# A change to a kernel

A Trainium2 kernel in raw Bass. Each change is traced through the code before it is run; then its result is given, and at the end why.

## The inputs

From the reference program:

~~~python
D_MODEL = 1024
BATCH = 1
SEQ = 256
DEPTH = 1
NORM_EPS = 1e-6
N_MOD = 6
MLA_HEADS = 8
MLA_Q_LORA = 768
MLA_KV_LORA = 256
MLA_NOPE = 64
MLA_ROPE = 32
MLA_QK = MLA_NOPE + MLA_ROPE
MLA_VDIM = 64
MLA_WIDTH = MLA_HEADS * MLA_VDIM
ROPE_THETA = 10000.0
ATTN_QBLOCK = 128
MOBA_HEADS = 8
MOBA_HDIM = 64
MOBA_WIDTH = MOBA_HEADS * MOBA_HDIM
MOBA_BLOCK = 256
MOBA_TOPK = 3
MOBA_QBLOCK = 32
D_MIX = MLA_WIDTH + MOBA_WIDTH
IN_WIDTHS = (MLA_Q_LORA, MLA_KV_LORA, MLA_ROPE, MOBA_WIDTH, MOBA_WIDTH, MOBA_WIDTH)
D_IN = sum(IN_WIDTHS)
REL_BUCKETS = 32
REL_MAX_DIST = 1024
PEER_NKEYS = 128
PEER_EXPERTS = PEER_NKEYS * PEER_NKEYS
PEER_HEADS = 8
PEER_TOPK = 16
PEER_DKEY = 128
PEER_HALF = PEER_DKEY // 2
PEER_TBLOCK = 128
kernel_name = "hymba_mla_moba_peer_adaln_layer"
_drawn_inputs = setup_inputs
def setup_inputs(seed: int = 0) -> dict:
    key = jax.random.key(seed)
    ks = jax.random.split(key, 20)
    f32 = jnp.float32
    def nrm(k, shape, scale):
        return jax.random.normal(k, shape, f32) * scale
    def gain(k, shape):
        return 1.0 + 0.02 * jax.random.normal(k, shape, f32)
    L, D = DEPTH, D_MODEL
    offset = jax.random.randint(ks[2], (BATCH, 1), 0, 1024, dtype=jnp.int32)
    return {
        "x": nrm(ks[0], (BATCH, SEQ, D), 1.0),
        "c": nrm(ks[1], (BATCH, D), 1.0),
        "positions": (jnp.arange(SEQ, dtype=jnp.int32)[None, :] + offset).astype(jnp.int32),
        "w_ada": nrm(ks[3], (L, D, N_MOD * D), 0.5 * D ** -0.5),
        "b_ada": nrm(ks[4], (L, N_MOD * D), 0.02),
        "g_mix": gain(ks[5], (L, D)),
        "w_in": nrm(ks[6], (L, D, D_IN), D ** -0.5),
        "g_qa": gain(ks[7], (L, MLA_Q_LORA)),
        "w_uq": nrm(ks[8], (L, MLA_Q_LORA, MLA_HEADS * MLA_QK), MLA_Q_LORA ** -0.5),
        "g_kva": gain(ks[9], (L, MLA_KV_LORA)),
        "w_ukv": nrm(ks[10], (L, MLA_KV_LORA, MLA_HEADS * (MLA_NOPE + MLA_VDIM)), MLA_KV_LORA ** -0.5),
        "rel_bias": nrm(ks[11], (REL_BUCKETS, MOBA_HEADS), 0.5),
        "w_out": nrm(ks[12], (L, D_MIX, D), D_MIX ** -0.5),
        "g_ffn": gain(ks[13], (L, D)),
        "w_pq": nrm(ks[14], (L, D, PEER_HEADS * PEER_DKEY), D ** -0.5),
        "peer_keys": nrm(ks[15], (L, PEER_HEADS, 2, PEER_NKEYS, PEER_HALF), PEER_HALF ** -0.5),
        "peer_u": nrm(ks[16], (L, PEER_EXPERTS, D), D ** -0.5),
        "peer_v": nrm(ks[17], (L, PEER_EXPERTS, D), PEER_HEADS ** -0.5),
        "g_final": gain(ks[18], (D,)),
    }
def setup_inputs(seed=0):
    import zlib
    import numpy as np
    out = dict(_drawn_inputs(seed))
    spreads = {}
    factors = {'b_ada': 3.813, 'g_mix': 8.0, 'g_qa': 8.0, 'g_kva': 8.0, 'g_ffn': 6.344, 'g_final': 2.914}
    for name, (base, spread) in spreads.items():
        noise = np.random.default_rng([zlib.crc32(name.encode()), seed]).standard_normal(out[name].shape)
        drawn = base * np.exp(spread * noise) if base else spread * noise
        out[name] = __import__('jax').numpy.asarray(drawn.astype(out[name].dtype))
    for name, factor in factors.items():
        out[name] = (out[name] * factor).astype(out[name].dtype)
    return out
~~~

## The kernel

This version passes the check below. Parts that the changes do not touch are left out, as marked.

~~~python
from contextlib import ExitStack
import numpy as np
import concourse.bass as bass
from concourse import mybir
F32 = mybir.dt.float32
F32R = mybir.dt.float32r
BF16 = mybir.dt.bfloat16
I32 = mybir.dt.int32
U32 = mybir.dt.uint32
ALU = mybir.AluOpType
ACT = mybir.ActivationFunctionType
AX = mybir.AxisListType
P = 128
T = 256
TT = T // P
D = 1024
KD = D // P
EPS = 1e-6
Q_LORA, KV_LORA = 768, 256
CQ, CKV = Q_LORA // P, KV_LORA // P
HEADS = 8
# ... lines 22 to 24 left out
PAIRS = HEADS // 2
NKEYS = 128
PH = 8
TOPK = 16
GT = 8
GROUPS = T // GT
# ... lines 31 to 36 left out
SH_A, SC_A, GT_A, SH_F, SC_F, GT_F = (KD * i for i in range(6))
ADA = 6 * KD
ADA_FIRST = 2 * KD
V_B, V_GMIX, V_GQA, V_GKVA, V_GFFN = 0, 48, 56, 62, 64
V_INV, V_SGN, V_EPS = 72, 73, 74
NVEC = 76
# ... lines 43 to 50 left out
TILES = ([("cq", i) for i in range(CQ)] + [("ckv", i) for i in range(CKV)] + [("kr", 0), ("kr", 1)]
         + [("mq", i) for i in range(PAIRS)] + [("mk", i) for i in range(PAIRS)]
         + [("mv", i) for i in range(TT)]
# ... lines 54 to 59 stand in the diff
    return TILES.index((kind, i))
def dve_reads(n):
    return sum(kind in DVE_READS for kind, _ in TILES[:n + 1])
def act_reads(n):
    return sum(kind in ACT_READS for kind, _ in TILES[:n + 1])
def build(nc, consts, vecs, c_row, positions, xT, w_ada, w_in, w_uq, w_ukv, rel, w_out, w_pq, keys, u_tab, v_tab,
          g_final, out):
    base = (nc.sbuf_base + 63) // 64 * 64
    def place(name, at, shape, dt=F32):
# ... lines 69 to 78 stand in the diff
    QR = place("QR", 2048, [P, HEADS, T])
    OT = place("OT", 4096, [P, KD, T])
    OTL = place("OTL", 4096, [P, KD, T], F32R)
    RT = place("RT", 4096, [P, 2, T])
    W_OP = place("W_OP", 6144, [P, KD + PH, D])
    W_OPL = place("W_OPL", 6144, [P, KD + PH, D], F32R)
    W_OPH = place("W_OPH", 28672, [P, 2, D], F32R)
    KEYS = place("KEYS", 24576, [P, PH, 2 * NKEYS])
    SC = place("SC", 28672, [P, TT * PH, 2, NKEYS])
# ... lines 88 to 96 left out
    AIU = place("AIU", 25600, [P, 2, TT * PH, TOPK], U32)
    AIF = place("AIF", 26112, [P, 2, TT * PH, TOPK])
    EQ = place("EQ", 26880, [P, 4, TOPK, TOPK])
    GSUM = place("GSUM", 27904, [P, TT * PH])
# ... lines 101 to 106 stand in the diff
    WH = place("WH", 34816, [P, 2, T], F32R)
    WL = place("WL", 35328, [P, 2, T], F32R)
    QM = place("QM", 36864, [P, HEADS, T])
    H2H = place("H2H", 36864, [P, KD, T], F32R)
    X1 = place("X1", 36864, [P, TT, D])
    KM = place("KM", 38912, [P, PAIRS, T])
    KN = place("KN", 39936, [P, PAIRS, T])
    H2L = place("H2L", 38912, [P, KD, T], F32R)
# ... lines 115 to 119 left out
    GTOK = place("GTOK", 40960, [P, TT * PH, TOPK])
    ITOK = place("ITOK", 41216, [P, 2, TT * PH, TOPK])
    RANKED = place("RANKED", 41728, [P, 3, T])
    J16 = place("J16", 42496, [P, TT, P], BF16)
    ID16 = place("ID16", 42624, [P, P], BF16)
# ... lines 125 to 130 stand in the diff
    HI = place("HI", 47104, [P, 2, D], F32R)
    OHJ = place("OHJ", 47104, [P, 2, GT, P])
    AWAY = place("AWAY", 49152, [P, 2, GT, P])
    SQ = place("SQ", 49152, [P, KD, T])
    PT = place("PT", 49152, [P, 2, 2, 2, P])
    LO = place("LO", 49152, [P, 2, D], F32R)
# ... lines 137 to 140 left out
    RSTD = place("RSTD", 51968, [P, T])
    CONST = place("CONST", 52224, [P, 512])
    IDENT, IOTA, MASK = CONST[:, 0:128], CONST[:, 128:256], CONST[:, 256:512]
    ONES = place("ONES", 52736, [P, P])
    VEC = place("VEC", 52864, [P, NVEC])
    MOD = place("MOD", 52952, [P, ADA])
    GAIN1 = place("GAIN1", 53000, [P, KD])
    GAIN2 = place("GAIN2", 53008, [P, KD])
    NMAX = place("NMAX", 53040, [P, 2, 2])
    SUM = place("SUM", 53048, [P, 2, 2])
    REC = place("REC", 53056, [P, 2, 2])
    SSQ = place("SSQ", 53064, [P, 3, TT])
    ANG = CQT
    with ExitStack() as ctx:
        PS = ctx.enter_context(nc.psum_tensor("PS", [P, 8, 512], F32))
# ... lines 156 to 172 stand in the diff
        s_y, s_x1, s_h2, s_h2h, s_h2l = (sem(n) for n in ("s_y", "s_x1", "s_h2", "s_h2h", "s_h2l"))
        s_q, s_qc, s_k, s_sc = (sem(n) for n in ("s_q", "s_qc", "s_k", "s_sc"))
        s_uh, s_ul, s_umm, s_gelu = (sem(n) for n in ("s_uh", "s_ul", "s_umm", "s_gelu"))
        s_tk, s_held, s_best, s_gexp, s_ranks, s_rt, s_ranked = (
            sem(n) for n in ("s_tk", "s_held", "s_best", "s_gexp", "s_ranks", "s_rt", "s_ranked"))
        s_diag, s_gtb, s_x1t, s_x1c, s_gtbc = (sem(n) for n in ("s_diag", "s_gtb", "s_x1t", "s_x1c", "s_gtbc"))
        s_z16, s_z, s_away, s_ohi, s_ohj, s_gmm, s_gated = (
            sem(n) for n in ("s_z16", "s_z", "s_away", "s_ohi", "s_ohj", "s_gmm", "s_gated"))
        s_vh, s_vl, s_vmm = sem("s_vh"), sem("s_vl"), sem("s_vmm")
        s_e1, s_e2, s_e3, s_e4, s_e5 = (sem(f"s_e{i}") for i in range(1, 6))
# ... lines 183 to 189 stand in the diff
            def load_ada(c):
                if c >= 4:
                    sp.wait_ge(s_ada, c - 3)
                sp.dma_start(RING[:, c % 4, :], w_ada[c]).then_inc(s_ring[c % 4], 16)
            def load_in(i):
                a, b = WIN_SPLIT[i], WIN_SPLIT[i + 1]
                sp.dma_start(W_IN[:, a:b].rearrange("p c k n -> p (c k n)"),
                             w_in[:, a * D:b * D]).then_inc(s_win[i], 16)
            for c in range(4):
                load_ada(c)
            sp.dma_start(XT[:], xT).then_inc(s_x, 16)
            sp.dma_start(VEC[:], vecs).then_inc(s_vec, 16)
            sp.dma_start(CONST[:], consts).then_inc(s_const, 16)
# ... lines 203 to 221 stand in the diff
            sp.dma_start(KEYS[:], keys).then_inc(s_keys, 16)
            for j in range(4):
                sp.wait_ge(s_ada, ADA - 3 + j)
                sp.dma_start(RING[:, j, :], u_tab[j]).then_inc(s_ring[j], 16)
            with sp.Fori(1, BLOCKS // 4) as i:
                for j in range(4):
                    sp.wait_ge(s_ul, i * 4 + j - 3)
                    sp.dma_start(RING[:, j, :], u_tab[bass.ds(i * 4 + j, 1)].rearrange("o p d -> (o p) d"))\
                      .then_inc(s_ring[j], 16)
            for j in range(4):
                sp.wait_ge(s_ul, BLOCKS - 3 + j)
                sp.dma_start(RING[:, j, :], v_tab[j]).then_inc(s_ring[j], 16)
            sp.wait_ge(s_umm, BLOCKS)
            sp.dma_start(GFB[:], g_final.partition_broadcast(P)).then_inc(s_gf, 16)
            with sp.Fori(1, BLOCKS // 4) as i:
                for j in range(4):
                    sp.wait_ge(s_vl, i * 4 + j - 3)
                    sp.dma_start(RING[:, j, :], v_tab[bass.ds(i * 4 + j, 1)].rearrange("o p d -> (o p) d"))\
                      .then_inc(s_ring[j], 16)
            for tt in range(TT):
                sp.wait_ge(s_e5, tt + 1)
                sp.dma_start(out[tt * P:(tt + 1) * P, :], EPI[:, tt, 0, :]).then_inc(s_out, 16)
            sp.wait_ge(s_out, 16 * TT)
        @block.gpsimd
        def _(pool):
            nc.gpsimd.memset(ONES[:], 1.0).then_inc(s_ones, 1)
            nc.gpsimd.memset(QM[:], 0.0).then_inc(s_zero, 1)
            pool.wait_ge(s_tile, 4)
# ... lines 250 to 252 left out
        def _(act):
            act.wait_ge(s_c, 16)
            nc.scalar.activation(SILU[:], SILU[:], ACT.Silu).then_inc(s_silu, 1)
# ... lines 256 to 278 stand in the diff
                    act.wait_ge(s_zero if kind == "mq" else s_zeroq, 1)
                    nc.scalar.copy(to[0:64, 2 * i, :], PS[0:64, bank, 0:T])
                    nc.scalar.copy(to[64:128, 2 * i + 1, :], PS[64:128, bank, 0:T]).then_inc(s_aread, 1)
                elif kind in ("mk", "kn"):
# ... lines 283 to 293 stand in the diff
                    act.wait_ge(s_y, c - 1)
                elif c >= KD + 2:
                    act.wait_ge(s_q, c - KD - 1)
                nc.scalar.copy(W_OPH[:, c % 2, :], W_OP[:, c, :]).then_inc(s_wh, 1)
            N = len(UNITS)
            for step in range(N + 3):
                if step < N:
# ... lines 301 to 305 left out
                    for j in range(2):
                        ins = nc.scalar.activation(PR[:, b, j, 0:W], S[:, b, j, 0:W], ACT.Exp,
                                                   bias=NMAX[:, b, j:j + 1], accum_out=SUM[:, b, j:j + 1])
# ... lines 309 to 318 left out
                if step >= 3:
# ... lines 320 to 323 left out
                    nc.scalar.copy(OT[64:128, g, qt * P:(qt + 1) * P], PS[64:128, b, P:2 * P]).then_inc(s_ot, 1)
                    if qt == TT - 1:
                        act.wait_ge(s_ot, u + 1)
                        nc.scalar.copy(OTH[:, g, :], OT[:, g, :]).then_inc(s_oth, 1)
                if step in (N, N + 1):
                    act.wait_ge(s_tile, len(TILES))
                    high(step - N)
            for d in range(KD):
# ... lines 332 to 349 stand in the diff
                    act.wait_ge(s_umm, at + j - 1)
                nc.scalar.copy(HI[:, j % 2, :], RING[:, j, :]).then_inc(s_uh, 1)
# ... lines 352 to 358 stand in the diff
                    u_step(j, i * 4)
            act.wait_ge(s_best, 1)
            nc.scalar.activation(GTOK[:], GTOK[:], ACT.Exp).then_inc(s_gexp, 1)
# ... lines 362 to 379 left out
            for b in range(4):
                act.wait_ge(s_x1t, b + 1)
                nc.scalar.copy(X1[:, b // 2, (b % 2) * 512:(b % 2 + 1) * 512], PS[:, b, :]).then_inc(s_x1c, 1)
# ... lines 383 to 390 left out
            def v_step(j, at, first=False):
                act.wait_ge(s_ring[j], at * 4 + ((ADA + BLOCKS) * 4 + 16))
# ... lines 393 to 396 left out
                nc.scalar.copy(HI[:, j % 2, :], RING[:, j, :]).then_inc(s_vh, 1)
# ... lines 398 to 406 left out
            for tt in range(TT):
                act.wait_ge(s_e2, tt + 1)
                nc.scalar.activation(EPI[:, tt, 0, :], EPI[:, tt, 1, :], ACT.Square,
                                     accum_out=SSQ[:, 0, tt:tt + 1]).then_inc(s_e3, 1)
            act.wait_ge(s_e3, TT)
            nc.scalar.activation(SSQ[:, 1, :], SSQ[:, 0, :], ACT.Sqrt, bias=VEC[:, V_EPS:V_EPS + 1],
                                 scale=1.0 / D).then_inc(s_e4, 1)
        @block.vector
        def _(dve):
            V = nc.vector
            done = [0]
            def step(ins):
# ... lines 419 to 438 stand in the diff
            step(V.tensor_scalar(ANG[:, 0, :], ANG[:, 1, :], VEC[:, V_INV:V_INV + 1], None, ALU.mult))
            step(V.tensor_scalar(ANG[:, 1, :], ANG[:, 0, :], 1.0 / TWO_PI, ROUND, ALU.mult, ALU.add))
            step(V.tensor_scalar(ANG[:, 1, :], ANG[:, 1, :], ROUND, None, ALU.subtract))
            for c in (C1, C2, C3):
                step(V.scalar_tensor_tensor(out=ANG[:, 0, :], in0=ANG[:, 1, :], scalar=-c, in1=ANG[:, 0, :],
                                            op0=ALU.mult, op1=ALU.add))
            step(V.tensor_scalar(ANG[:, 1, :], ANG[:, 0, :], PI_IN, -PI_IN, ALU.min, ALU.max))
# ... lines 446 to 463 stand in the diff
                dve.wait_ge(s_tile, n + 2)
                dve.wait_ge(s_rope, 1 + rotated[0])
                V.tensor_tensor(RT[:, 0, :], a, COS[:], ALU.mult).then_inc(s_dread, 1)
                V.tensor_tensor(RT[:, 1, :], b, SIN[:], ALU.mult).then_inc(s_dread, 1)
                dve.wait_ge(s_dread, dve_reads(n + 1))
                if i is None:
                    V.tensor_tensor(KR[:], RT[:, 0, :], RT[:, 1, :], ALU.add).then_inc(s_rope, 1)
                else:
                    for h in range(4):
                        r = slice(32 * h, 32 * h + 32)
# ... lines 474 to 509 stand in the diff
                V.tensor_tensor(W_OPL[:, c, :], W_OP[:, c, :], W_OPH[:, c % 2, :].bitcast(F32), ALU.subtract)\
                 .then_inc(s_wl, 1)
            def attention_low(g):
                dve.wait_ge(s_oth, g + 1)
                V.tensor_tensor(OTL[:, g, :], OT[:, g, :], OTH[:, g, :].bitcast(F32), ALU.subtract).then_inc(s_otl, 1)
# ... lines 515 to 520 stand in the diff
                    W = P * (qt + 1)
                    dve.wait_ge(s_s, u + 1)
                    if u >= 2:
                        dve.wait_ge(s_p, u - 1)
                    if g == PAIRS and qt == 0:
                        dve.wait_ge(s_bias, 16)
                        V.tensor_tensor(BT[:], BT[:], MASK.unsqueeze(1).broadcast_to([P, HEADS, T]), ALU.add)\
                         .then_inc(s_mask, 1)
                        dve.wait_ge(s_mask, 1)
                    if g < PAIRS:
                        V.scalar_tensor_tensor(out=S[:, b, :, 0:W],
# ... lines 532 to 534 left out
                                               op0=ALU.mult, op1=ALU.add).then_inc(s_sm, 1)
                    else:
                        h = 2 * (g - PAIRS)
                        V.scalar_tensor_tensor(out=S[:, b, :, 0:W],
                                               in0=PS[:, 4 + b, 0:2 * W].rearrange("p (j k) -> p j k", j=2),
                                               scalar=MOBA_SCALE, in1=BT[:, h:h + 2, T - W:T],
                                               op0=ALU.mult, op1=ALU.add).then_inc(s_sm, 1)
                    dve.wait_ge(s_sm, u + 1)
                    V.tensor_reduce(NMAX[:, b, :], S[:, b, :, 0:W], AX.X, ALU.max, negate=True).then_inc(s_nm, 1)
                if at >= 1:
                    u, b = at - 1, (at - 1) % 2
                    W = P * (UNITS[u][1] + 1)
                    dve.wait_ge(s_p, u + 1)
                    step(V.reciprocal(REC[:, b, :], SUM[:, b, :]))
# ... lines 549 to 554 stand in the diff
            low_part(1)
            for d in range(KD):
                dve.wait_ge(s_y, d + 1)
                V.scalar_tensor_tensor(out=XT[:, d, :], in0=PS[:, d % 4, 0:T],
# ... lines 559 to 568 stand in the diff
                dve.wait_ge(s_uh, at + j + 1)
                V.tensor_tensor(LO[:, j % 2, :], RING[:, j, :], HI[:, j % 2, :].bitcast(F32), ALU.subtract)\
                 .then_inc(s_ul, 1)
# ... lines 572 to 578 stand in the diff
                    ins.then_inc(s_tk, 1)
                    count[0] += 1
                def settled(steps):
# ... lines 582 to 587 stand in the diff
                    if n % 2 == 0:
                        settled(1)
# ... lines 590 to 689 left out
            def onehot_j(j, g):
# ... lines 691 to 693 left out
                V.scalar_tensor_tensor(out=OHJ[:, j], in0=PS[:, 2 * j:2 * j + 2, :].rearrange("p b (t i) -> p (b t) i", i=P),
                                       scalar=0.0, in1=RANKED[:, 0, bass.ds(g * GT, GT)].unsqueeze(2).broadcast_to([P, GT, P]),
                                       op0=ALU.is_equal, op1=ALU.mult).then_inc(s_ohj, 1)
# ... lines 697 to 712 left out
            def v_low(j, at):
# ... lines 714 to 716 left out
                V.tensor_tensor(WL[:, j % 2, :], AG[:, bass.ds(at + j, 1), :].rearrange("p o t -> p (o t)"),
                                WH[:, j % 2, :].bitcast(F32), ALU.subtract).then_inc(s_e1, 1)
# ... lines 719 to 724 left out
            for tt in range(TT):
                step(V.tensor_tensor(EPI[:, tt, 0, :], PS[:, 2 * tt:2 * tt + 2, :].rearrange("p a b -> p (a b)"), GTB[:],
                                     ALU.mult))
                V.tensor_tensor(EPI[:, tt, 1, :], EPI[:, tt, 0, :], X1[:, tt, :], ALU.add).then_inc(s_e2, 1)
# ... lines 729 to 731 left out
            for tt in range(TT):
                V.scalar_tensor_tensor(out=EPI[:, tt, 0, :], in0=EPI[:, tt, 1, :], scalar=SSQ[:, 2, tt:tt + 1],
                                       in1=GFB[:], op0=ALU.mult, op1=ALU.mult).then_inc(s_e5, 1)
        @block.tensor
        def _(pe):
            mm = nc.tensor.matmul
            def sum_squares(bank, first, count):
                for k in range(count):
                    ins = mm(PS[:, bank, 0:T], ONES[:], SQ[:, first + k, :], start=(k == 0), stop=(k == count - 1))
                ins.then_inc(s_ssq, 1)
# ... lines 742 to 781 stand in the diff
                    sum_squares(5, CQ, CKV)
            N = len(UNITS)
            pe.wait_ge(s_aread, act_reads(len(TILES) - 1))
            pe.wait_ge(s_rope, 4)
# ... lines 786 to 825 left out
            def in_parts(o, c, hi_ready, hi, lo_ready, lo):
                wh = W_OPH[:, c % 2, :].rearrange("p (k n) -> p k n", k=KD)
                wl = W_OPL[:, c, :].rearrange("p (k n) -> p k n", k=KD)
# ... lines 829 to 833 left out
                for k in range(KD):
                    if c % KD == 0:
                        pe.wait_ge(lo_ready, k + 1)
                    mm(o, wh[:, k, :], lo[:, k, :], start=False, stop=False)
                pe.wait_ge(s_wl, c + 1)
# ... lines 839 to 851 stand in the diff
                    pe.wait_ge(s_qc, h - 3)
                in_parts(PS[:, h % 4, 0:T], KD + h, s_h2h, H2H, s_h2l, H2L).then_inc(s_q, 1)
            pe.wait_ge(s_keys, 16)
            pe.wait_ge(s_root, 4)
            for n in range(TT * PH):
                tt, h = n // PH, n % PH
                pe.wait_ge(s_qc, h + 1 if tt == 0 else PH)
                if n >= 4:
                    pe.wait_ge(s_sc, n - 3)
                mm(PS[:, 4 + n % 4, 0:T], QP[:, h, tt * P:(tt + 1) * P], KEYS[:, h, :], start=True, stop=True).then_inc(s_k, 1)
            pe.wait_ge(s_h2l, KD)
            def u_block(j, at, first=False):
# ... lines 864 to 866 left out
                hi = HI[:, j % 2, :].rearrange("p (k e) -> p k e", k=KD)
                lo = LO[:, j % 2, :].rearrange("p (k e) -> p k e", k=KD)
# ... lines 869 to 924 left out
            for tt in range(TT):
                first, last = tt * GROUPS // TT, (tt + 1) * GROUPS // TT
# ... lines 927 to 964 left out
def kernel(x, c, positions, w_ada, b_ada, g_mix, w_in, g_qa, w_uq, g_kva, w_ukv, rel_bias, w_out, g_ffn, w_pq,
# ... lines 966 to 969 left out
    A = np.asarray
# ... lines 971 to 983 left out
    for at, v in ((V_B, A(b_ada)[0]), (V_GMIX, A(g_mix)[0]), (V_GQA, A(g_qa)[0]),
                  (V_GKVA, A(g_kva)[0]), (V_GFFN, A(g_ffn)[0])):
# ... lines 986 to 1005 left out
    kn = A(w_ukv)[0][:, (heads + np.arange(64)).ravel()]
# ... lines 1007 to 1010 left out
    rel = f(A(rel_bias)[t5_bucket(distance)].transpose(0, 2, 1))
# ... lines 1012 to 1031 left out
~~~

## The check

Each version is built for the chip and then run in the instruction-level simulator with its race detector on. The run must end, and the outputs must be finite and agree with the reference within bounds. A version can fail by a data race, a semaphore race, a deadlock, NaN or inf, wrong values, a read of memory that it has not written, or a refusal by the build. The simulator fills memory that was never written with NaN and refuses most reads of bytes that still belong to an earlier tile.

## Change 1, to the kernel above

~~~diff
--- before.py
+++ after.py
@@ -54,6 +54,17 @@
          + [("qn", i) for i in range(PAIRS)] + [("qr", i) for i in range(4)]
          + [("kn", i) for i in range(PAIRS)] + [("v", i) for i in range(TT)])
 Z_TILES = TILES.index(("qn", 0))
+Z_CHUNKS, UQ_CHUNKS = 22, 8
+CHUNKS = Z_CHUNKS + UQ_CHUNKS + 2
+def last_chunk(n):
+    kind, i = TILES[n]
+    if kind == "mv":
+        return Z_CHUNKS - 1
+    if kind in ("qn", "qr"):
+        return Z_CHUNKS + i + (PAIRS if kind == "qr" else 0)
+    if kind in ("kn", "v"):
+        return CHUNKS - 2 + (kind == "v")
+    return n
 DVE_READS = ("cq", "ckv", "kr", "qr")
 ACT_READS = ("mq", "mk", "mv", "qn", "kn", "v")
 def tile_no(kind, i=0):
@@ -69,10 +80,13 @@
         return nc.alloc_sbuf_tensor_at(name, shape, dt, offset=base + 4 * at)
     AG = place("AG", 0, [P, BLOCKS, T])
     W_IN = place("W_IN", 0, [P, 22, KD, P])
-    W_MV = W_IN[:, 18:22].rearrange("p c k n -> p (c k n)").rearrange("p (k n) -> p k n", k=KD)
     W_UQ = place("W_UQ", 22528, [P, 8, CQ, P])
-    W_UKV = place("W_UKV", 28672, [P, 4, CKV, P])
-    W_UV = place("W_UV", 29696, [P, CKV, 512])
+    W_UKV = place("W_UKV", 28672, [P, 2, D])
+    W_INL = place("W_INL", 0, [P, Z_CHUNKS, D], F32R)
+    W_UQL = place("W_UQL", 22528, [P, UQ_CHUNKS, CQ * P], F32R)
+    W_UKVL = place("W_UKVL", 28672, [P, 2, D], F32R)
+    CQH = place("CQH", 6144, [P, CQ + CKV, T], F32R)
+    RSTD2 = place("RSTD2", 31744, [P, T])
     SILU = place("SILU", 30720, [P, D])
     BT = place("BT", 22528, [P, HEADS, T])
     QN = place("QN", 0, [P, HEADS, T])
@@ -101,6 +115,7 @@
     GREC = place("GREC", 27920, [P, TT * PH])
     XT = place("XT", 32768, [P, KD, T])
     HT = place("HT", 34816, [P, KD, T])
+    HTL = place("HTL", 34816, [P, KD, T], F32R)
     OTH = place("OTH", 34816, [P, KD, T], F32R)
     OHI = place("OHI", 34816, [P, 2, GT, P])
     DIAG = place("DIAG", 34816, [P, KD, P])
@@ -125,6 +140,10 @@
     ONE16 = place("ONE16", 42688, [P, P], BF16)
     NI16 = place("NI16", 42752, [P, P], BF16)
     RING = place("RING", 43008, [P, 4, D])
+    HTH = place("HTH", 43008, [P, KD, T], F32R)
+    WZH = place("WZH", 45056, [P, 2, D], F32R)
+    WUH = place("WUH", 49152, [P, 2, D], F32R)
+    CQL = place("CQL", 47104, [P, CQ + CKV, T], F32R)
     CQT = place("CQT", 47104, [P, CQ + CKV, T])
     S = place("S", 47104, [P, 2, 2, T])
     PR = place("PR", 48128, [P, 2, 2, T])
@@ -156,17 +175,18 @@
         def sem(name):
             return ctx.enter_context(nc.semaphore(name))
         s_const, s_vec, s_pos, s_x, s_bias = (sem(n) for n in ("s_const", "s_vec", "s_pos", "s_x", "s_bias"))
-        s_win = [sem(f"s_win{i}") for i in range(5)]
+        s_win = [sem(f"s_win{i}") for i in range(6)]
         s_wuq, s_wukv, s_wout, s_wpq, s_keys = (sem(n) for n in ("s_wuq", "s_wukv", "s_wout", "s_wpq", "s_keys"))
         s_ring = [sem(f"s_ring{j}") for j in range(4)]
         s_gf, s_out = sem("s_gf"), sem("s_out")
         s_ones, s_zero, s_zeroq = sem("s_ones"), sem("s_zero"), sem("s_zeroq")
         s_c, s_silu = sem("s_c"), sem("s_silu")
         s_sq, s_ssq, s_root, s_rstd = sem("s_sq"), sem("s_ssq"), sem("s_root"), sem("s_rstd")
-        s_ada, s_modc, s_h = sem("s_ada"), sem("s_modc"), sem("s_h")
+        s_ada, s_xn, s_gain, s_h = sem("s_ada"), sem("s_xn"), sem("s_gain"), sem("s_h")
         s_ang, s_trig = sem("s_ang"), sem("s_trig")
+        s_zh, s_zl, s_mv, s_hh, s_hl = (sem(n) for n in ("s_zh", "s_zl", "s_mv", "s_hh", "s_hl"))
         s_tile, s_dread, s_aread = sem("s_tile"), sem("s_dread"), sem("s_aread")
-        s_lat, s_rope, s_mask = sem("s_lat"), sem("s_rope"), sem("s_mask")
+        s_lat, s_lath, s_latl, s_rope, s_mask = (sem(n) for n in ("s_lat", "s_lath", "s_latl", "s_rope", "s_mask"))
         s_s, s_sm, s_nm, s_p, s_pn, s_t, s_pt, s_o, s_ot = (
             sem(n) for n in ("s_s", "s_sm", "s_nm", "s_p", "s_pn", "s_t", "s_pt", "s_o", "s_ot"))
         s_oth, s_otl, s_wh, s_wl = (sem(n) for n in ("s_oth", "s_otl", "s_wh", "s_wl"))
@@ -183,7 +203,7 @@
         s_d = sem("s_d")
         block = ctx.enter_context(nc.Block())
         UNITS = [(g, qt) for g in range(2 * PAIRS) for qt in range(TT)]
-        WIN_SPLIT = [0, 6, 10, 14, 18, 22]
+        WIN_SPLIT = [0, 2, 6, 10, 14, 18, 22]
         @block.sync
         def _(sp):
             sp.dma_start(SILU[:], c_row.partition_broadcast(P)).then_inc(s_c, 16)
@@ -203,19 +223,17 @@
             sp.dma_start(ANG[:, 0, :].bitcast(I32), positions.partition_broadcast(P)).then_inc(s_pos, 16)
             for c in range(4, ADA_FIRST):
                 load_ada(c)
-            load_in(0)
-            load_in(1)
-            for c in range(ADA_FIRST, ADA_FIRST + 4):
-                load_ada(c)
-            for i in range(2, 5):
+            for i in range(6):
                 load_in(i)
             sp.dma_start(W_UQ[:], w_uq).then_inc(s_wuq, 16)
-            sp.dma_start(W_UKV[:], w_ukv[:, 0:1024]).then_inc(s_wukv, 16)
-            sp.dma_start(W_UV[:], w_ukv[:, 1024:2048]).then_inc(s_wukv, 16)
-            for c in range(ADA_FIRST + 4, ADA):
+            sp.dma_start(W_UKV[:].rearrange("p c n -> p (c n)"), w_ukv).then_inc(s_wukv, 16)
+            sp.wait_ge(s_tile, Z_TILES)
+            for c in range(ADA_FIRST, ADA_FIRST + 12):
                 load_ada(c)
-            sp.wait_ge(s_tile, Z_TILES)
+            sp.wait_ge(s_tile, len(TILES))
             sp.dma_start(W_OP[:, 0:KD].rearrange("p c n -> p (c n)"), w_out).then_inc(s_wout, 16)
+            for c in range(ADA_FIRST + 12, ADA):
+                load_ada(c)
             sp.dma_start(W_OP[:, KD:].rearrange("p c n -> p (c n)"), w_pq).then_inc(s_wpq, 16)
             sp.wait_ge(s_tile, tile_no("qr", 3) + 1)
             sp.dma_start(BT[:], rel).then_inc(s_bias, 16)
@@ -256,23 +274,52 @@
             act.wait_ge(s_x, 16)
             for k in range(KD):
                 nc.scalar.activation(SQ[:, k, :], XT[:, k, :], ACT.Square).then_inc(s_sq, 1)
-            def root(n, width, bank):
+            def root(n, width, bank, to):
                 act.wait_ge(s_ssq, n + 1)
-                nc.scalar.activation(RSTD[:], PS[:, bank, 0:T], ACT.Sqrt, bias=VEC[:, V_EPS:V_EPS + 1],
+                nc.scalar.activation(to[:], PS[:, bank, 0:T], ACT.Sqrt, bias=VEC[:, V_EPS:V_EPS + 1],
                                      scale=1.0 / width).then_inc(s_root, 1)
+            act.wait_ge(s_vec, 16)
+            root(0, D, 5, RSTD)
+            def z_high(c):
+                if c < Z_CHUNKS:
+                    if c < 2:
+                        act.wait_ge(s_ada, ADA_FIRST)
+                    act.wait_ge(s_win[[c < b for b in WIN_SPLIT[1:]].index(True)], 16)
+                    src, to = W_IN[:, c].rearrange("p k n -> p (k n)"), WZH[:, c % 2, :]
+                elif c < CHUNKS - 2:
+                    act.wait_ge(s_ssq, 3)
+                    act.wait_ge(s_wuq, 16)
+                    src, to = W_UQ[:, c - Z_CHUNKS].rearrange("p k n -> p (k n)"), WUH[:, c % 2, 0:CQ * P]
+                else:
+                    act.wait_ge(s_wukv, 16)
+                    src, to = W_UKV[:, c - CHUNKS + 2, :], WUH[:, c % 2, :]
+                if Z_CHUNKS - 4 <= c - 2 < Z_CHUNKS - 1:
+                    act.wait_ge(s_mv, c - 2 - (Z_CHUNKS - 4) + 1)
+                elif c >= 2:
+                    act.wait_ge(s_tile, [last_chunk(n) for n in range(len(TILES))].index(c - 2) + 1
+                                if c - 2 != Z_CHUNKS - 1 else Z_TILES)
+                nc.scalar.copy(to, src).then_inc(s_zh, 1)
+            def latent_high(k):
+                act.wait_ge(s_lat, k + 1)
+                nc.scalar.copy(CQH[:, k, :], CQT[:, k, :]).then_inc(s_lath, 1)
+            z_high(0)
+            act.wait_ge(s_gain, 1)
+            act.wait_ge(s_xn, KD)
+            for k in range(KD):
+                nc.scalar.activation(HTH[:, k, :], HT[:, k, :], ACT.Identity, scale=GAIN1[:, k:k + 1],
+                                     bias=MOD[:, SH_A + k:SH_A + k + 1]).then_inc(s_hh, 1)
+            z_high(1)
             act.wait_ge(s_ang, 1)
             nc.scalar.activation(SIN[:], ANG[:, 1, :], ACT.Sin).then_inc(s_trig, 1)
             nc.scalar.activation(COS[:], ANG[:, 2, :], ACT.Sin).then_inc(s_trig, 1)
-            act.wait_ge(s_vec, 16)
-            root(0, D, 5)
             for n, (kind, i) in enumerate(TILES):
                 bank = n % 4
+                for c in range(last_chunk(n - 1) + 3 if n else 2, min(last_chunk(n) + 3, CHUNKS)):
+                    z_high(c)
                 if kind in ACT_READS:
                     act.wait_ge(s_tile, n + 1)
                 if kind in ("cq", "ckv"):
                     act.wait_ge(s_dread, n + 1)
-                    if n == 0:
-                        act.wait_ge(s_ssq, 1)
                     nc.scalar.activation(SQ[:, n, :], CQT[:, n, :], ACT.Square).then_inc(s_sq, 1)
                 elif kind in ("mq", "qn"):
                     to = QM if kind == "mq" else QN
@@ -283,11 +330,16 @@
                     nc.scalar.copy((KM if kind == "mk" else KN)[:, i, :], PS[:, bank, 0:T]).then_inc(s_aread, 1)
                 elif kind in ACT_READS:
                     nc.scalar.copy((VM if kind == "mv" else VN)[:, i, :], PS[:, bank, :]).then_inc(s_aread, 1)
-                if (kind, i) == ("ckv", CKV - 1):
-                    act.wait_ge(s_h, 2 * KD)
-                    root(1, Q_LORA, 4)
-                    act.wait_ge(s_lat, CQ)
-                    root(2, KV_LORA, 5)
+                if n == 9:
+                    act.wait_ge(s_xn, KD)
+                    root(1, Q_LORA, 4, RSTD)
+                    root(2, KV_LORA, 5, RSTD2)
+                if n == 14:
+                    for k in range(CQ):
+                        latent_high(k)
+                if n == 16:
+                    for k in range(CQ, CQ + CKV):
+                        latent_high(k)
             def high(c):
                 act.wait_ge(s_wout if c < KD else s_wpq, 16)
                 if 2 <= c < KD + 2:
@@ -332,18 +384,16 @@
                 high(d + 2)
                 act.wait_ge(s_x1, d + 1)
                 nc.scalar.activation(SQ[:, d, :], XT[:, d, :], ACT.Square).then_inc(s_sq, 1)
-            root(3, D, 4)
+            root(3, D, 4, RSTD)
             for k in range(KD):
                 act.wait_ge(s_h2, k + 1)
-                nc.scalar.copy(H2H[:, k, :], HT[:, k, :]).then_inc(s_h2h, 1)
+                nc.scalar.activation(H2H[:, k, :], HT[:, k, :], ACT.Identity, bias=MOD[:, SH_F + k:SH_F + k + 1])\
+                  .then_inc(s_h2h, 1)
             for h in range(PH):
                 act.wait_ge(s_q, h + 1)
                 if h < PH - 2:
                     high(KD + 2 + h)
                 nc.scalar.copy(QP[:, h, :], PS[:, h % 4, 0:T]).then_inc(s_qc, 1)
-            for n in range(TT * PH):
-                act.wait_ge(s_k, n + 1)
-                nc.scalar.copy(SC[:, n].rearrange("p a b -> p (a b)"), PS[:, 4 + n % 4, 0:T]).then_inc(s_sc, 1)
             def u_step(j, at, first=False):
                 act.wait_ge(s_ring[j], at * 4 + (ADA * 4 + 16))
                 if not first or j >= 2:
@@ -352,7 +402,12 @@
                 if not first or j >= 2:
                     nc.scalar.activation(AG[:, bass.ds(at + j - 2, 1), :].rearrange("p o t -> p (o t)"),
                                          PS[:, (j + 2) % 4, 0:T], ACT.Gelu).then_inc(s_gelu, 1)
-            for j in range(4):
+            u_step(0, 0, first=True)
+            u_step(1, 0, first=True)
+            for n in range(TT * PH):
+                act.wait_ge(s_k, n + 1)
+                nc.scalar.copy(SC[:, n].rearrange("p a b -> p (a b)"), PS[:, 4 + n % 4, 0:T]).then_inc(s_sc, 1)
+            for j in (2, 3):
                 u_step(j, 0, first=True)
             with act.Fori(1, 24) as i:
                 for j in range(4):
@@ -419,20 +474,46 @@
                 ins.then_inc(s_d, 1)
                 done[0] += 1
                 dve.wait_ge(s_d, done[0])
-            def modulated(gain, shift, n, to):
-                dve.wait_ge(s_root, n)
-                step(V.reciprocal(RSTD[:], RSTD[:]))
-                for k in range(KD):
-                    step(V.tensor_tensor(HT[:, k, :], XT[:, k, :], RSTD[:], ALU.mult))
-                    V.tensor_scalar(HT[:, k, :], HT[:, k, :], gain[:, k:k + 1], MOD[:, shift + k:shift + k + 1],
-                                    ALU.mult, ALU.add).then_inc(to, 1)
             def ada(c):
                 dve.wait_ge(s_ring[c % 4], 16 * (c // 4 + 1))
                 w = RING[:, c % 4, :]
                 V.tensor_tensor_reduce(w, w, SILU[:], 1.0, 0.0, ALU.mult, ALU.add, MOD[:, c:c + 1]).then_inc(s_ada, 1)
             dve.wait_ge(s_silu, 1)
-            for c in range(8):
+            for c in range(12):
                 ada(c)
+            dve.wait_ge(s_root, 1)
+            step(V.reciprocal(RSTD[:], RSTD[:]))
+            for k in range(KD):
+                V.tensor_tensor(HT[:, k, :], XT[:, k, :], RSTD[:], ALU.mult).then_inc(s_xn, 1)
+            for c in range(12, ADA_FIRST):
+                ada(c)
+            dve.wait_ge(s_ada, ADA_FIRST)
+            step(V.tensor_tensor(MOD[:, 0:ADA_FIRST], MOD[:, 0:ADA_FIRST], VEC[:, V_B:V_B + ADA_FIRST], ALU.add))
+            V.scalar_tensor_tensor(out=GAIN1[:], in0=MOD[:, SC_A:SC_A + KD], scalar=1.0,
+                                   in1=VEC[:, V_GMIX:V_GMIX + KD], op0=ALU.add, op1=ALU.mult).then_inc(s_gain, 1)
+            dve.wait_ge(s_gain, 1)
+            dve.wait_ge(s_xn, KD)
+            def z_low(c):
+                dve.wait_ge(s_zh, c + 1)
+                if c < Z_CHUNKS:
+                    a, h, to = W_IN[:, c].rearrange("p k n -> p (k n)"), WZH[:, c % 2, :], W_INL[:, c, :]
+                elif c < CHUNKS - 2:
+                    a, h, to = (W_UQ[:, c - Z_CHUNKS].rearrange("p k n -> p (k n)"), WUH[:, c % 2, 0:CQ * P],
+                                W_UQL[:, c - Z_CHUNKS, :])
+                else:
+                    a, h, to = W_UKV[:, c - CHUNKS + 2, :], WUH[:, c % 2, :], W_UKVL[:, c - CHUNKS + 2, :]
+                V.tensor_tensor(to, a, h.bitcast(F32), ALU.subtract).then_inc(s_zl, 1)
+            for k in range(KD + 1):
+                if k < KD:
+                    dve.wait_ge(s_hh, k + 1)
+                    V.tensor_scalar(HT[:, k, :], HT[:, k, :], GAIN1[:, k:k + 1], MOD[:, SH_A + k:SH_A + k + 1],
+                                    ALU.mult, ALU.add).then_inc(s_h, 1)
+                if k >= 1:
+                    dve.wait_ge(s_h, k)
+                    V.tensor_tensor(HTL[:, k - 1, :], HT[:, k - 1, :], HTH[:, k - 1, :].bitcast(F32), ALU.subtract)\
+                     .then_inc(s_hl, 1)
+            z_low(0)
+            z_low(1)
             dve.wait_ge(s_vec, 16)
             dve.wait_ge(s_pos, 16)
             step(V.tensor_copy(ANG[:, 1, :], ANG[:, 0, :].bitcast(I32)))
@@ -446,18 +527,10 @@
             step(V.scalar_tensor_tensor(out=ANG[:, 2, :], in0=ANG[:, 1, :], scalar=-1.0, in1=ANG[:, 1, :],
                                         op0=ALU.mult, op1=ALU.max))
             V.tensor_scalar(ANG[:, 2, :], ANG[:, 2, :], -1.0, HALF_PI, ALU.mult, ALU.add).then_inc(s_ang, 1)
-            for c in range(8, ADA_FIRST):
-                ada(c)
-            dve.wait_ge(s_ada, ADA_FIRST)
-            step(V.tensor_tensor(MOD[:, 0:ADA_FIRST], MOD[:, 0:ADA_FIRST], VEC[:, V_B:V_B + ADA_FIRST], ALU.add))
-            step(V.scalar_tensor_tensor(out=GAIN1[:], in0=MOD[:, SC_A:SC_A + KD], scalar=1.0,
-                                        in1=VEC[:, V_GMIX:V_GMIX + KD], op0=ALU.add, op1=ALU.mult))
-            modulated(GAIN1, SH_A, 1, s_h)
             dve.wait_ge(s_trig, 2)
             V.tensor_scalar(SIN[:], SIN[:], VEC[:, V_SGN:V_SGN + 1], None, ALU.mult).then_inc(s_rope, 1)
             dve.wait_ge(s_rope, 1)
             dve.wait_ge(s_const, 16)
-            nc.vector.sem_inc(s_h, KD)
             rotated = [0]
             def rotate(n, i):
                 a, b = PS[:, n % 4, 0:T], PS[:, (n + 1) % 4, 0:T]
@@ -474,36 +547,40 @@
                         ins = V.tensor_tensor(QR[r, 4 * i + h, :], RT[r, 0, :], RT[r, 1, :], ALU.add)
                     ins.then_inc(s_rope, 1)
                 rotated[0] += 1
-            def latent(first, count, gain):
-                step(V.reciprocal(RSTD[:], RSTD[:]))
-                for i in range(count):
-                    V.scalar_tensor_tensor(out=CQT[:, first + i, :], in0=CQT[:, first + i, :],
-                                           scalar=VEC[:, gain + i:gain + i + 1], in1=RSTD[:],
-                                           op0=ALU.mult, op1=ALU.mult).then_inc(s_lat, 1)
+            def latent(k):
+                gain, rstd = (V_GQA + k, RSTD) if k < CQ else (V_GKVA + k - CQ, RSTD2)
+                V.scalar_tensor_tensor(out=CQT[:, k, :], in0=CQT[:, k, :], scalar=VEC[:, gain:gain + 1], in1=rstd[:],
+                                       op0=ALU.mult, op1=ALU.mult).then_inc(s_lat, 1)
+            def latent_low(k):
+                dve.wait_ge(s_lath, k + 1)
+                V.tensor_tensor(CQL[:, k, :], CQT[:, k, :], CQH[:, k, :].bitcast(F32), ALU.subtract).then_inc(s_latl, 1)
+            LATENTS = {11: (0, 1, 2), 12: (3, 4, 5), 14: (6, 7)}
+            LATENT_LOWS = {15: (0, 1, 2), 16: (3, 4, 5), 17: (6, 7)}
             for n, (kind, i) in enumerate(TILES):
                 if kind in ("cq", "ckv"):
                     dve.wait_ge(s_tile, n + 1)
                     V.tensor_copy(CQT[:, n, :], PS[:, n % 4, 0:T]).then_inc(s_dread, 1)
-                    if (kind, i) == ("ckv", CKV - 1):
-                        dve.wait_ge(s_root, 2)
-                        dve.wait_ge(s_dread, n + 1)
-                        latent(0, CQ, V_GQA)
-                        dve.wait_ge(s_root, 3)
-                        latent(CQ, CKV, V_GKVA)
                 elif kind == "kr" and i == 0:
                     rotate(n, None)
-                    for c in range(ADA_FIRST, ADA):
-                        ada(c)
                 elif kind == "qr" and i % 2 == 0:
                     if i == 0:
                         dve.wait_ge(s_zeroq, 2)
                     rotate(n, i // 2)
-            dve.wait_ge(s_ada, ADA)
-            V.tensor_tensor(MOD[:, ADA_FIRST:ADA], MOD[:, ADA_FIRST:ADA],
-                            VEC[:, V_B + ADA_FIRST:V_B + ADA], ALU.add).then_inc(s_modc, 1)
-            dve.wait_ge(s_modc, 1)
-            step(V.scalar_tensor_tensor(out=GAIN2[:], in0=MOD[:, SC_F:SC_F + KD], scalar=1.0,
-                                        in1=VEC[:, V_GFFN:V_GFFN + KD], op0=ALU.add, op1=ALU.mult))
+                for c in range(last_chunk(n - 1) + 3 if n else 2, min(last_chunk(n) + 3, CHUNKS)):
+                    z_low(c)
+                if n == 10:
+                    dve.wait_ge(s_root, 2)
+                    step(V.reciprocal(RSTD[:], RSTD[:]))
+                if n == 13:
+                    dve.wait_ge(s_root, 3)
+                    step(V.reciprocal(RSTD2[:], RSTD2[:]))
+                for k in LATENTS.get(n, ()):
+                    latent(k)
+                for k in LATENT_LOWS.get(n, ()):
+                    latent_low(k)
+                if n >= Z_TILES:
+                    ada(n - Z_TILES + ADA_FIRST)
+            made = ADA_FIRST + len(TILES) - Z_TILES
             N = len(UNITS)
             def low_part(c):
                 dve.wait_ge(s_wh, c + 1)
@@ -515,6 +592,8 @@
             for at in range(N + 1):
                 if at >= 6 and at % 2 == 0:
                     attention_low(at // 2 - 3)
+                if made + at < ADA:
+                    ada(made + at)
                 if at < N:
                     u, b = at, at % 2
                     g, qt = UNITS[u]
@@ -549,6 +628,13 @@
                     for j in range(2):
                         ins = V.tensor_scalar(PR[:, b, j, 0:W], PR[:, b, j, 0:W], REC[:, b, j:j + 1], None, ALU.mult)
                     ins.then_inc(s_pn, 1)
+            for c in range(made + N + 1, ADA):
+                ada(c)
+            dve.wait_ge(s_ada, ADA)
+            step(V.tensor_tensor(MOD[:, ADA_FIRST:ADA], MOD[:, ADA_FIRST:ADA],
+                                 VEC[:, V_B + ADA_FIRST:V_B + ADA], ALU.add))
+            step(V.scalar_tensor_tensor(out=GAIN2[:], in0=MOD[:, SC_F:SC_F + KD], scalar=1.0,
+                                        in1=VEC[:, V_GFFN:V_GFFN + KD], op0=ALU.add, op1=ALU.mult))
             attention_low(2 * PAIRS - 2)
             low_part(0)
             attention_low(2 * PAIRS - 1)
@@ -559,10 +645,15 @@
                                        scalar=MOD[:, GT_A + d:GT_A + d + 1], in1=XT[:, d, :],
                                        op0=ALU.mult, op1=ALU.add).then_inc(s_x1, 1)
                 low_part(d + 2)
-            modulated(GAIN2, SH_F, 4, s_h2)
+            dve.wait_ge(s_root, 4)
+            step(V.reciprocal(RSTD[:], RSTD[:]))
+            for k in range(KD):
+                V.scalar_tensor_tensor(out=HT[:, k, :], in0=XT[:, k, :], scalar=GAIN2[:, k:k + 1], in1=RSTD[:],
+                                       op0=ALU.mult, op1=ALU.mult).then_inc(s_h2, 1)
             for k in range(KD):
                 dve.wait_ge(s_h2h, k + 1)
-                V.tensor_tensor(H2L[:, k, :], HT[:, k, :], H2H[:, k, :].bitcast(F32), ALU.subtract).then_inc(s_h2l, 1)
+                V.scalar_tensor_tensor(out=H2L[:, k, :], in0=HT[:, k, :], scalar=MOD[:, SH_F + k:SH_F + k + 1],
+                                       in1=H2H[:, k, :].bitcast(F32), op0=ALU.add, op1=ALU.subtract).then_inc(s_h2l, 1)
             for h in range(PH - 2):
                 low_part(KD + 2 + h)
             def low(j, at):
@@ -572,7 +663,6 @@
             PAIR = range(2)
             HALVES = [(a, p) for a in PAIR for p in range(2)]
             STEPS = 37
-            dve.wait_ge(s_sc, TT * PH)
             with dve.Fori(0, TT * PH // 2) as w:
                 count = [0]
                 def ranked(ins):
@@ -582,6 +672,7 @@
                     dve.wait_ge(s_tk, w * STEPS + (count[0] - steps))
                     V.sem_inc(s_held, 1)
                 low(0, w * 8)
+                dve.wait_ge(s_sc, TT * PH)
                 for a in PAIR:
                     ranked(V.tensor_copy(WK[:, a], SC[:, bass.ds(w * 2 + a, 1)].rearrange("p o a b -> p (o a) b")))
                 for n, (a, p) in enumerate(HALVES):
@@ -742,40 +833,69 @@
             pe.wait_ge(s_ones, 1)
             pe.wait_ge(s_sq, KD)
             sum_squares(5, 0, KD)
-            W_OF = {"cq": 0, "ckv": 6, "kr": 8, "mq": 10, "mk": 14}
+            def stationary_in_parts(o, c, wh, wl, hi, lo, count):
+                pe.wait_ge(s_zh, c + 1)
+                if c == Z_CHUNKS:
+                    pe.wait_ge(s_lath, CQ + CKV)
+                for k in range(count):
+                    if c == 0:
+                        pe.wait_ge(s_hh, k + 1)
+                    mm(o, wh[:, k, :], hi[:, k, :], start=(k == 0), stop=False)
+                if c == Z_CHUNKS:
+                    pe.wait_ge(s_latl, CQ + CKV)
+                for k in range(count):
+                    if c == 0:
+                        pe.wait_ge(s_hl, k + 1)
+                    mm(o, wh[:, k, :], lo[:, k, :], start=False, stop=False)
+                pe.wait_ge(s_zl, c + 1)
+                for k in range(count):
+                    ins = mm(o, wl[:, k, :], hi[:, k, :], start=False, stop=(k == count - 1))
+                return ins
+            def moving_in_parts(o, c, wh, wl, hi, lo, tt, at, count, first, last):
+                t = slice(tt * P, (tt + 1) * P)
+                pe.wait_ge(s_zh, c + 1)
+                for k in range(count):
+                    w = wh[:, k * 512:(k + 1) * 512]
+                    mm(o, hi[:, at + k, t], w, start=(first and k == 0), stop=False)
+                    mm(o, lo[:, at + k, t], w, start=False, stop=False)
+                pe.wait_ge(s_zl, c + 1)
+                for k in range(count):
+                    ins = mm(o, hi[:, at + k, t], wl[:, k * 512:(k + 1) * 512], start=False, stop=(last and k == count - 1))
+                return ins
             for n, (kind, i) in enumerate(TILES):
                 bank = n % 4
-                if n >= 4:
-                    if TILES[n - 4][0] in DVE_READS:
-                        pe.wait_ge(s_dread, dve_reads(n - 4))
-                    if TILES[n - 4][0] in ACT_READS:
-                        pe.wait_ge(s_aread, act_reads(n - 4))
-                if kind in W_OF:
-                    c = W_OF[kind] + i
-                    pe.wait_ge(s_win[[c < b for b in WIN_SPLIT[1:]].index(True)], 16)
-                    for k in range(KD):
-                        if n == 0:
-                            pe.wait_ge(s_h, k + 1)
-                        ins = mm(PS[:, bank, 0:T], W_IN[:, c, k, :], HT[:, k, :], start=(k == 0), stop=(k == KD - 1))
-                elif kind == "mv":
-                    pe.wait_ge(s_win[4], 16)
-                    for k in range(KD):
-                        ins = mm(PS[:, bank, :], HT[:, k, i * P:(i + 1) * P], W_MV[:, k, :], start=(k == 0), stop=(k == KD - 1))
-                elif kind in ("qn", "qr"):
-                    pe.wait_ge(s_wuq, 16)
-                    pe.wait_ge(s_lat, CQ)
-                    c = i + (PAIRS if kind == "qr" else 0)
-                    for k in range(CQ):
-                        ins = mm(PS[:, bank, 0:T], W_UQ[:, c, k, :], CQT[:, k, :], start=(k == 0), stop=(k == CQ - 1))
+                for m in ((n - 4, n - 3) if (kind, i) == ("mv", 0) else (n - 4,) if n >= 4 else ()):
+                    if TILES[m][0] in DVE_READS:
+                        pe.wait_ge(s_dread, dve_reads(m))
+                    if TILES[m][0] in ACT_READS:
+                        pe.wait_ge(s_aread, act_reads(m))
+                c, o = last_chunk(n), PS[:, bank, 0:T]
+                if kind in ("qn", "qr"):
+                    wh = WUH[:, c % 2, 0:CQ * P].rearrange("p (k n) -> p k n", k=CQ)
+                    wl = W_UQL[:, c - Z_CHUNKS, :].rearrange("p (k n) -> p k n", k=CQ)
+                    ins = stationary_in_parts(o, c, wh, wl, CQH[:, 0:CQ], CQL[:, 0:CQ], CQ)
                 elif kind == "kn":
-                    pe.wait_ge(s_wukv, 32)
-                    pe.wait_ge(s_lat, CQ + CKV)
-                    for k in range(CKV):
-                        ins = mm(PS[:, bank, 0:T], W_UKV[:, i, k, :], CQT[:, CQ + k, :], start=(k == 0), stop=(k == CKV - 1))
-                else:
-                    for k in range(CKV):
-                        ins = mm(PS[:, bank, :], CQT[:, CQ + k, i * P:(i + 1) * P], W_UV[:, k, :], start=(k == 0), stop=(k == CKV - 1))
-                ins.then_inc(s_tile, 1)
+                    r = slice(i * CKV * P, (i + 1) * CKV * P)
+                    wh = WUH[:, c % 2, r].rearrange("p (k n) -> p k n", k=CKV)
+                    wl = W_UKVL[:, 0, r].rearrange("p (k n) -> p k n", k=CKV)
+                    ins = stationary_in_parts(o, c, wh, wl, CQH[:, CQ:], CQL[:, CQ:], CKV)
+                elif kind == "v":
+                    ins = moving_in_parts(PS[:, bank, :], c, WUH[:, c % 2, :], W_UKVL[:, 1, :], CQH, CQL, i, CQ, CKV, True, True)
+                elif kind == "mv" and i == 0:
+                    for q in range(4):
+                        for tt in range(TT):
+                            ins = moving_in_parts(PS[:, bank + tt, :], Z_CHUNKS - 4 + q, WZH[:, q % 2, :],
+                                                  W_INL[:, Z_CHUNKS - 4 + q, :], HTH, HTL, tt, 2 * q, 2, q == 0, q == 3)
+                            if q == 3:
+                                ins.then_inc(s_tile, 1)
+                        if q < 3:
+                            ins.then_inc(s_mv, 1)
+                elif kind != "mv":
+                    wh = WZH[:, c % 2, :].rearrange("p (k n) -> p k n", k=KD)
+                    wl = W_INL[:, c, :].rearrange("p (k n) -> p k n", k=KD)
+                    ins = stationary_in_parts(o, c, wh, wl, HTH, HTL, KD)
+                if kind != "mv":
+                    ins.then_inc(s_tile, 1)
                 if (kind, i) == ("kr", 0):
                     pe.wait_ge(s_sq, KD + CQ + CKV)
                     sum_squares(4, 0, CQ)
@@ -839,13 +959,20 @@
                 for k in range(KD):
                     ins = mm(o, wl[:, k, :], hi[:, k, :], start=False, stop=(k == KD - 1))
                 return ins
+            def square(k):
+                pe.wait_ge(s_sq, KD + CQ + CKV + k + 1)
+                ins = mm(PS[:, 4, 0:T], ONES[:], SQ[:, k, :], start=(k == 0), stop=(k == KD - 1))
+                if k == KD - 1:
+                    ins.then_inc(s_ssq, 1)
             pe.wait_ge(s_ot, N)
             for d in range(KD):
                 if d >= 4:
                     pe.wait_ge(s_x1, d - 3)
                 in_parts(PS[:, d % 4, 0:T], d, s_oth, OTH, s_otl, OTL).then_inc(s_y, 1)
-            pe.wait_ge(s_sq, KD + CQ + CKV + KD)
-            sum_squares(4, 0, KD)
+                if d >= 2:
+                    square(d - 2)
+            square(KD - 2)
+            square(KD - 1)
             pe.wait_ge(s_x1, KD)
             for h in range(PH):
                 if h >= 4:
~~~

### Trace

1. Hunks, in order.
- Chunk table: `Z_CHUNKS`=22, `CHUNKS`=32, `last_chunk`.
- Placements: W_INL, W_UQL, W_UKVL alias W_IN, W_UQ, W_UKV. CQH 6144–8192; RSTD2 31744–32000; HTL on HT; HTH 43008–45056 and WZH 45056–47104 on RING; WUH 49152–51200 on SQ; CQL on CQT.
- Semaphores: six `s_win`; `s_xn`, `s_gain`, `s_zh`, `s_zl`, `s_mv`, `s_hh`, `s_hl`, `s_lath`, `s_latl` added; `s_modc` removed.
- SP: load order of RING, W_IN and W_OP altered.
- ACT: `z_high`, HTH, `latent_high`, two roots, score copies moved after two `u_step`s.
- DVE: `z_low`, HTL, latents per tile, `ada` spread over tiles and attention units, H2 rewritten, `s_sc` wait moved.
- PE: three-part products, mv over two banks, `square` interleaved.

2. Counts. TILES holds 6+2+2+4+4+2 = 20 before "qn", so `Z_TILES`=20. Then 4+4+4+2 = 14, so `len(TILES)`=34. Chunks run 0–17 for tiles 0–17, 18–21 for mv, 22–29 for qn/qr, 30 for kn, 31 for v. `ADA_FIRST`=16, `ADA`=48.

3. Is RING free when HTH and WZH take it? The first 16 loads are reduced by `ada(0..15)`. HTH comes after `act.wait_ge(s_gain, 1)`, which DVE raises after `dve.wait_ge(s_ada, ADA_FIRST)`; WZH 0 and 1 wait `s_ada` 16 directly. The next ring load, c=16, follows `sp.wait_ge(s_tile, Z_TILES)`, after every Z matmul. The uses are disjoint in time.

4. Is the start cyclic? DVE does `ada(0..11)`, then waits `s_root` 1. ACT gives that in `root(0, D, 5, RSTD)` before `z_high(0)`, from PE's first sum, which needs only SQ and ONES. DVE then gives `s_xn` 8, `ada(12..15)` and `s_gain`; ACT gives `s_hh`, DVE `s_h` and `s_hl`. It closes.

5. `z_high`/`z_low` slots. Trip c=2 waits `s_tile` 1, so chunk 0's PE readers are finished, and PE's `s_zl` wait covers DVE's read. Middle, n=18: c runs from 20 to 23. c=20 waits `s_mv` 1, c=21 `s_mv` 2, c=22 `s_mv` 3 and `s_ssq` 3, c=23 `s_tile` 20. mv part q uses slot q%2, equal to (18+q)%2. DVE has finished `z_low(19)` at n=17, so PE can raise `s_mv` 1. Last: c=31 at n=27 waits `s_tile` 28, whose chunk 29 was split at n=25. Each `rotate` also needs tile n+1: n=8 needs chunk 9, split at n=7; n=26 needs chunk 29, split at n=25. No cycle.

6. In-place low parts: ACT reads W_IN[c], raises `s_zh`, then DVE overwrites the same words as W_INL[c]. PE reads only after `s_zl`. CQH covers chunks 6 and 7, written at ACT n=14 and 16 after ACT has waited beyond `s_tile` 8. CQL overwrites CQT row by row after `s_lath`, so ACT has read the row. WUH replaces SQ after all three sums, by `s_ssq` 3.

7. Is any PSUM bank reused too soon? mv tile 18 fills banks 2 and 3, and waits for tiles 14 and 15 through `for m in ((n - 4, n - 3) ...`. The sums sit in banks 4 and 5. Nothing is left open here. The Trainium skill's PSUM page calls an unguarded same-bank access of two engines an error; these waits guard it.

8. Roots and latents: RSTD is rewritten by `root(1)` after `s_xn` 8; DVE inverts it at n=10, uses it at 11 and 12, and RSTD2 at 13 and 14. ACT makes `latent_high` at 14 and 16, DVE the lows at 15–17. PE needs 8 of each at chunk 22. All precede that tile.

9. The ring queue from c=16 on. DVE does `ada(n - Z_TILES + ADA_FIRST)` at n=20..33: c=16..29. SP issues 16..27 after `s_tile` 20, then halts on `sp.wait_ge(s_tile, len(TILES))`. At n=32 DVE waits for load 28, not yet issued. Can PE still reach `s_tile` 34? All `z_low` are finished by n=27, rotations by n=26, and tiles 32 and 33 need only ACT reads of kn tiles. PE gets there; SP goes on to W_OP and load 28.

10. The same queue in attention. `made` = 16+14 = 30. At unit `at`, DVE runs `ada(30 + at)` before that unit's work. SP's order is now: W_OP first half, `for c in range(ADA_FIRST + 12, ADA): load_ada(c)`, W_OP second half, and only then `sp.dma_start(BT[:], rel).then_inc(s_bias, 16)`. Each load obeys `sp.wait_ge(s_ada, c - 3)`; the last, c=47, needs `s_ada` 44.

11. When is BT needed? UNITS is ordered by g then qt, so `g == PAIRS and qt == 0` is u = 8. There DVE stands at `dve.wait_ge(s_bias, 16)`. By then it has issued `ada(0)` to `ada(38)`, so `s_ada` is at most 39.
- load 42 needs 39: passes.
- load 43 needs 40: requires `ada(39)`, which DVE issues at `at`=9, after unit 8.
SP is stuck on `s_ada` ≥ 40; DVE is stuck on `s_bias` ≥ 16.

12. Can anything break this cycle? `s_ada` is raised only inside `ada`, on DVE. `s_bias` is raised only by the BT load, and the SP hunk is contiguous through that line. Before the change `ada` for c≥16 ran whole at tile 8 on DVE, so SP never depended on attention progress before BT; the diff moved those trips without moving BT. DVE reaches u=8 on its own: `ada(38)` needs load 38, which needs `s_ada` 35, already there, and units 0–7 use no BT. The cycle is therefore met on every schedule.

13. Remaining places. HT in the second norm lacks the shift, which ACT adds as bias into H2H and DVE adds again into H2L: the parts sum to the shifted value. `square(k)` waits for `s_sq` 16+k+1 and only the last raises `s_ssq`: total 4, as `root(3, ...)` wants. The first two `u_step`s before the score copies need HI, loads and nothing from scores, though part of that code is left out. These come after the stall anyway.

14. Weighing: the ring aliasing in steps 3, 5 and 6 is ordered, and no earlier race was found on the printed lines. The certain fault is the cycle between SP's load 43 and DVE's wait for BT at unit 8. The forecast is that the run stops there, a deadlock.

Verdict before the run: it deadlocks (chance of passing: 3 in 100).

### Result

The version deadlocked.

~~~text
DeadlockException: Deadlock detected!
simulate(): machine quiescent with 13 timeline(s) still parked — deadlock:
  Core 0: DVE waits for SP, SP waits for DVE.
  The program has branches, so an instruction said to be still to come may never run.
  Core 0: DVE is stuck at I-1630 (TensorTensor, kernel.py:606): s_bias (Sem104) is 0 and must be >= 16. SP I-252 (DMACopy, kernel.py:239) would add 16, but comes 6 instructions after I-241, where SP is stuck.
  Core 0: SP is stuck at I-241 (DMACopy, kernel.py:213): s_ada (Sem131) is 39 and must be >= 40. DVE I-4901 (ISA, kernel.py:480) would add 1, but comes 7 instructions after I-1630, where DVE is stuck; 8 more instructions would add to it.
  Core 0: PL is stuck at I-4777 (
~~~

## Trying a fix

Steps 10 to 12 found this cycle: DVE is parked at `s_bias` 0 of 16, SP at `s_ada` 39 of 40, before load 43. The message is cut at PL. BT must be queued before the ring loads that need attention progress; `s_tile` 34 already covers `tile_no("qr", 3) + 1`, 28.

~~~diff
--- before.py
+++ after.py
@@ -232,10 +232,9 @@
                 load_ada(c)
             sp.wait_ge(s_tile, len(TILES))
+            sp.dma_start(BT[:], rel).then_inc(s_bias, 16)
             sp.dma_start(W_OP[:, 0:KD].rearrange("p c n -> p (c n)"), w_out).then_inc(s_wout, 16)
             for c in range(ADA_FIRST + 12, ADA):
                 load_ada(c)
             sp.dma_start(W_OP[:, KD:].rearrange("p c n -> p (c n)"), w_pq).then_inc(s_wpq, 16)
-            sp.wait_ge(s_tile, tile_no("qr", 3) + 1)
-            sp.dma_start(BT[:], rel).then_inc(s_bias, 16)
             sp.dma_start(KEYS[:], keys).then_inc(s_keys, 16)
             for j in range(4):
~~~

BT now waits only for tile 34, so unit 8 gets `s_bias`, and load `30 + at` needs `s_ada` of `27 + at`, which DVE has passed. BT covers 22528–24576: dead W_UQ words, clear of W_OP, which ends at 22528, and of KEYS. W_OP's second half and KEYS have readers only after attention. The main risk is a later fault that the stall hid, in the second norm, the moved score copies or left-out lines. Chance of passing: 85 in 100.

The patched version passed the check.

The run confirms that with BT ahead of loads 28 to 47 no cycle is left, in the simulator; the patched version was not run on a chip. It cures the fault and gives up no part of the change. BT still waits for tile 34 where 28 would do. The cause's "must be queued before the ring loads that need attention progress" is too strong: loads 34 to 42 need it and pass, so a place before load 43 suffices.

## Why change 1 failed

The rule, from the code, is that a later instruction cannot free an earlier wait on its own queue. Before the change the vector queue reduced chunks 16 to 47 during tile 8, so the ring loads ahead of BT never needed attention progress. A chip would hang too: the Trainium skill's page on debugging hangs lists unsatisfiable semaphore waits as a cause.

The trace in hindsight. The forecast was right. Step 11 decided it, with the value that load 43 needs and the trip that would give it. Steps 10 and 12 hold as well: the order of the queue, and the absence of another printed line that raises either semaphore before the stall.

Step 13 rests partly on left-out lines of the u blocks and says so. The result settles that the start, the chunk splitting and the first eight attention units do not block earlier. The patched version keeps the split buffers and the aliasing of steps 3, 5 and 6 untouched, so its run raised no objection to them in the simulator.

To carry over. When work that frees a ring of buffers is spread over a later loop, check every load queued behind those ring loads: compute the ring semaphore's value at the loop trip that first needs such a load, and compare it with the largest value the queue must see before issuing it.
